# Early prefetch of the second quad's down-projection weights, with the related waits and the point where the residual is seeded

A Trainium2 kernel in raw Bass, reviewed for correctness before it was run.

## The reference

~~~python
import jax, jax.numpy as jnp
from jax import lax
import numpy as np
D_MODEL = 1024
BATCH = 1
SEQ = 256
DEPTH = 1
CONV_WIDTH = 512
CONV_KERNEL = 3
N_HEADS = 8
HEAD_DIM = 64
ATTN_WIDTH = N_HEADS * HEAD_DIM
MOBA_BLOCK = 256
MOBA_TOPK = 3
QUERY_CHUNK = 32
N_GROUPS = 4
EXPERTS_PER_GROUP = 8
N_EXPERTS = N_GROUPS * EXPERTS_PER_GROUP
EXPERT_TOPK = 2
D_EXPERT = 256
LN_EPS = 1e-5
IN_COLS = 3 * CONV_WIDTH + 3 * ATTN_WIDTH + 2 * D_MODEL
SPLITS = [CONV_WIDTH, 2 * CONV_WIDTH, 3 * CONV_WIDTH,
          3 * CONV_WIDTH + ATTN_WIDTH, 3 * CONV_WIDTH + 2 * ATTN_WIDTH,
          3 * CONV_WIDTH + 3 * ATTN_WIDTH, 3 * CONV_WIDTH + 3 * ATTN_WIDTH + D_MODEL]
kernel_name = 'hybrid_conv_moba_hmoe'
def layer_norm(x, g, b):
    xf = x.astype(jnp.float32)
    mu = jnp.mean(xf, axis=-1, keepdims=True)
    var = jnp.mean(jnp.square(xf - mu), axis=-1, keepdims=True)
    return ((xf - mu) * lax.rsqrt(var + LN_EPS) * g + b).astype(x.dtype)
def causal_depthwise_conv(u, w):
    return lax.conv_general_dilated(
        u, w[:, None, :].astype(u.dtype), window_strides=(1,),
        padding=[(CONV_KERNEL - 1, 0)], dimension_numbers=('NWC', 'WIO', 'NWC'),
        feature_group_count=u.shape[-1])
def alibi_slopes():
    return jnp.asarray(2.0 ** (-8.0 * np.arange(1, N_HEADS + 1) / N_HEADS), jnp.float32)
def moba_attention(q, k, v, slopes):
    nb_, h_, s_, hd = q.shape
    s_pad = -(-s_ // MOBA_BLOCK) * MOBA_BLOCK
    pad = ((0, 0), (0, 0), (0, s_pad - s_), (0, 0))
    nblk = s_pad // MOBA_BLOCK
    kb = jnp.pad(k, pad).reshape(nb_, h_, nblk, MOBA_BLOCK, hd)
    vb = jnp.pad(v, pad).reshape(nb_, h_, nblk, MOBA_BLOCK, hd)
    kmean = jnp.mean(kb, axis=3)
    topk = min(MOBA_TOPK, nblk)
    n_chunks = s_ // QUERY_CHUNK
    qc = q.reshape(nb_, h_, n_chunks, QUERY_CHUNK, hd).transpose(2, 0, 1, 3, 4)
    scale = HEAD_DIM ** -0.5
    bidx = jnp.arange(nb_)[:, None, None, None]
    hidx = jnp.arange(h_)[None, :, None, None]
    offs = jnp.arange(MOBA_BLOCK)
    blk_ids = jnp.arange(nblk)
    def chunk_step(args):
        ci, qi = args
        t = ci * QUERY_CHUNK + jnp.arange(QUERY_CHUNK)
        own = (ci * QUERY_CHUNK) // MOBA_BLOCK
        gate = jnp.einsum('bhqd,bhnd->bhqn', qi, kmean).astype(jnp.float32)
        gate = jnp.where(blk_ids < own, gate, -jnp.inf)
        _, sel = lax.top_k(gate, topk)
        sel_valid = sel < own
        k_sel = kb[bidx, hidx, sel]
        v_sel = vb[bidx, hidx, sel]
        pos_past = sel[..., None] * MOBA_BLOCK + offs
        s_past = jnp.einsum('bhqd,bhqnkd->bhqnk', qi, k_sel).astype(jnp.float32) * scale
        s_past = s_past - slopes[:, None, None, None] * (t[:, None, None] - pos_past)
        s_past = jnp.where(sel_valid[..., None], s_past, -jnp.inf)
        k_own = lax.dynamic_slice_in_dim(kb, own, 1, axis=2)[:, :, 0]
        v_own = lax.dynamic_slice_in_dim(vb, own, 1, axis=2)[:, :, 0]
        pos_own = own * MOBA_BLOCK + offs
        s_own = jnp.einsum('bhqd,bhkd->bhqk', qi, k_own).astype(jnp.float32) * scale
        s_own = s_own - slopes[:, None, None] * (t[:, None] - pos_own)
        s_own = jnp.where(pos_own <= t[:, None], s_own, -jnp.inf)
        scores = jnp.concatenate(
            [s_past.reshape(nb_, h_, QUERY_CHUNK, topk * MOBA_BLOCK), s_own], axis=-1)
        p = jax.nn.softmax(scores, axis=-1).astype(v.dtype)
        p_past = p[..., :topk * MOBA_BLOCK].reshape(nb_, h_, QUERY_CHUNK, topk, MOBA_BLOCK)
        p_own = p[..., topk * MOBA_BLOCK:]
        return (jnp.einsum('bhqnk,bhqnkd->bhqd', p_past, v_sel)
                + jnp.einsum('bhqk,bhkd->bhqd', p_own, v_own))
    out = lax.map(chunk_step, (jnp.arange(n_chunks), qc))
    return out.transpose(1, 2, 0, 3, 4).reshape(nb_, h_, s_, hd)
def hybrid_mixer(x, w_in, conv_w, w_out_conv, w_out_attn, w_o, slopes):
    nb_, s_, _ = x.shape
    proj = jnp.einsum('bsd,dc->bsc', x, w_in)
    c_b, c_c, c_x, q, k, v, g_a, g_b = jnp.split(proj, SPLITS, axis=-1)
    y_conv = jnp.einsum('bsc,cd->bsd', c_b * causal_depthwise_conv(c_c * c_x, conv_w), w_out_conv)
    heads = lambda z: z.reshape(nb_, s_, N_HEADS, HEAD_DIM).transpose(0, 2, 1, 3)
    o = moba_attention(heads(q), heads(k), heads(v), slopes)
    o = o.transpose(0, 2, 1, 3).reshape(nb_, s_, ATTN_WIDTH)
    y_attn = jnp.einsum('bsc,cd->bsd', o, w_out_attn)
    y = jax.nn.sigmoid(g_a) * y_conv + jax.nn.sigmoid(g_b) * y_attn
    return jnp.einsum('bsd,de->bse', y, w_o)
def hierarchical_moe(x, w_router_group, w_router_expert, w_gate, w_up, w_down):
    nb_, s_, d_ = x.shape
    xt = x.reshape(-1, d_)
    g_prob = jax.nn.softmax((xt @ w_router_group).astype(jnp.float32), axis=-1)
    g_top_p, g_top = lax.top_k(g_prob, 1)
    e_logits = (xt @ w_router_expert).astype(jnp.float32).reshape(-1, N_GROUPS, EXPERTS_PER_GROUP)
    e_in_group = jnp.take_along_axis(e_logits, g_top[:, :, None], axis=1)[:, 0]
    e_top_logit, e_top = lax.top_k(e_in_group, EXPERT_TOPK)
    gate = g_top_p * jax.nn.softmax(e_top_logit, axis=-1)
    expert_id = g_top * EXPERTS_PER_GROUP + e_top
    combine = jnp.sum(jax.nn.one_hot(expert_id, N_EXPERTS, dtype=jnp.float32)
                      * gate[..., None], axis=1)
    h = (jax.nn.silu(jnp.einsum('td,edf->tef', xt, w_gate))
         * jnp.einsum('td,edf->tef', xt, w_up)
         * combine[..., None].astype(x.dtype))
    return jnp.einsum('tef,efd->td', h, w_down).reshape(nb_, s_, d_)
def setup_inputs(seed: int = 0) -> dict:
    key = jax.random.key(seed)
    ks = jax.random.split(key, 16)
    beta = (8.0 * DEPTH) ** -0.25
    nrm = lambda k, shape, sc: jax.random.normal(k, shape, jnp.float32) * sc
    ones = lambda n: jnp.ones((n,), jnp.float32)
    col_scale = jnp.concatenate([
        ones(CONV_WIDTH), ones(CONV_WIDTH), beta * ones(CONV_WIDTH),
        ones(ATTN_WIDTH), ones(ATTN_WIDTH), beta * ones(ATTN_WIDTH), ones(2 * D_MODEL)])
    return {
        'x': nrm(ks[0], (BATCH, SEQ, D_MODEL), 1.0),
        'w_in': nrm(ks[1], (DEPTH, D_MODEL, IN_COLS), D_MODEL ** -0.5) * col_scale,
        'conv_w': nrm(ks[2], (DEPTH, CONV_KERNEL, CONV_WIDTH), CONV_KERNEL ** -0.5),
        'w_out_conv': nrm(ks[3], (DEPTH, CONV_WIDTH, D_MODEL), beta * CONV_WIDTH ** -0.5),
        'w_out_attn': nrm(ks[4], (DEPTH, ATTN_WIDTH, D_MODEL), beta * ATTN_WIDTH ** -0.5),
        'w_o': nrm(ks[5], (DEPTH, D_MODEL, D_MODEL), beta * D_MODEL ** -0.5),
        'ln1_g': 1.0 + nrm(ks[6], (DEPTH, D_MODEL), 0.02),
        'ln1_b': nrm(ks[7], (DEPTH, D_MODEL), 0.02),
        'w_router_group': nrm(ks[8], (DEPTH, D_MODEL, N_GROUPS), D_MODEL ** -0.5),
        'w_router_expert': nrm(ks[9], (DEPTH, D_MODEL, N_EXPERTS), D_MODEL ** -0.5),
        'w_gate': nrm(ks[10], (DEPTH, N_EXPERTS, D_MODEL, D_EXPERT), beta * D_MODEL ** -0.5),
        'w_up': nrm(ks[11], (DEPTH, N_EXPERTS, D_MODEL, D_EXPERT), beta * D_MODEL ** -0.5),
        'w_down': nrm(ks[12], (DEPTH, N_EXPERTS, D_EXPERT, D_MODEL), beta * D_EXPERT ** -0.5),
        'ln2_g': 1.0 + nrm(ks[13], (DEPTH, D_MODEL), 0.02),
        'ln2_b': nrm(ks[14], (DEPTH, D_MODEL), 0.02),
    }
def reference(x, w_in, conv_w, w_out_conv, w_out_attn, w_o, ln1_g, ln1_b,
              w_router_group, w_router_expert, w_gate, w_up, w_down, ln2_g, ln2_b):
    alpha = (2.0 * DEPTH) ** 0.25
    slopes = alibi_slopes()
    for l in range(DEPTH):
        mix = hybrid_mixer(x, w_in[l], conv_w[l], w_out_conv[l], w_out_attn[l], w_o[l], slopes)
        x = layer_norm(alpha * x + mix, ln1_g[l], ln1_b[l])
        ffn = hierarchical_moe(x, w_router_group[l], w_router_expert[l], w_gate[l], w_up[l], w_down[l])
        x = layer_norm(alpha * x + ffn, ln2_g[l], ln2_b[l])
    return x
_drawn_inputs = setup_inputs
def setup_inputs(seed=0):
    import zlib
    import numpy as np
    out = dict(_drawn_inputs(seed))
    spreads = {}
    factors = {'ln1_b': 2.755, 'ln2_g': 7.51, 'ln2_b': 7.873, 'ln1_g': 2.675}
    for name, (base, spread) in spreads.items():
        noise = np.random.default_rng([zlib.crc32(name.encode()), seed]).standard_normal(out[name].shape)
        drawn = base * np.exp(spread * noise) if base else spread * noise
        out[name] = __import__('jax').numpy.asarray(drawn.astype(out[name].dtype))
    for name, factor in factors.items():
        out[name] = (out[name] * factor).astype(out[name].dtype)
    return out
~~~

## The kernel before

This version passed the check below.

Parts that the change does not touch are left out, as marked.

~~~python
import numpy as np
import concourse.bass as bass
from concourse import mybir
from contextlib import ExitStack
F32 = mybir.dt.float32
F32R = mybir.dt.float32r
BF16 = mybir.dt.bfloat16
I32 = mybir.dt.int32
ALU = mybir.AluOpType
ACT = mybir.ActivationFunctionType
AX = mybir.AxisListType
P = 128
SEQ, DM = 256, 1024
TT = SEQ // P
KC = DM // P
CW, AW = 512, 512
CC = CW // P
NH, HD = 8, 64
NG, EPG, DE = 4, 8, 256
NE = NG * EPG
FC = DE // P
QE = 4
NQ = NE // QE
SLOTS = P // QE
NL = NG + NE
EPS = 1e-5
ALPHA = 2.0 ** 0.25
SCALE = HD ** -0.5
MASKED = -1e30
MAX_ROUNDS = NQ + TT * SEQ // SLOTS
N_CONSTS = 12
N_SMALL = 16 * 7
FAR = 1e6
COL_B, COL_C, COL_X, COL_Q, COL_K, COL_V = (CW * i for i in range(6))
COL_GA = 3 * CW + 3 * AW
COL_GB = COL_GA + DM
GRP = 2 * P
NRAW, NSPL = 2, 4
HALF = 512
X1_PARTS = TT
Y_PIECES = ((4, 0, HALF), (5, HALF, HALF + HALF // 2), (6, HALF + HALF // 2, DM))
NY = len(Y_PIECES)
WARM_X, WARM_UNIT, WARM_NORM = 8, 8, 4
WARM_ROUND = 4, 3
WARM_LAST = 4
WARM_ROUTE = 14
KHALF = KC // 2
def hybrid_block(nc, x, w_in, conv_w, w_out_conv, w_out_attn, w_o, ln1_g, ln1_b,
                 w_router_group, w_router_expert, w_gate, w_up, w_down, ln2_g, ln2_b, out):
    x_v = x[0, :, :].rearrange("(t p) d -> p t d", p=P)
    out_v = out[0, :, :].rearrange("(t p) d -> p t d", p=P)
    win_v = w_in[0, :, :].rearrange("(p k) c -> p k c", k=KC)
    wc_v = w_out_conv[0, :, :].rearrange("(j p) d -> p j d", p=P)
    wa_v = w_out_attn[0, :, :].rearrange("(j p) d -> p j d", p=P)
    wo_v = w_o[0, :, :].rearrange("(j p) d -> p j d", p=P)
    convw_v = conv_w[0, :, :].rearrange("i (j p) -> p j i", p=P)
    gcol_v = ln1_g[0, :].rearrange("(p k) -> p k", k=KC)
    bcol_v = ln1_b[0, :].rearrange("(p k) -> p k", k=KC)
    wrg_v = w_router_group[0, :, :].rearrange("(p k) g -> p k g", k=KC)
    wre_v = w_router_expert[0, :, :].rearrange("(p k) e -> p k e", k=KC)
    wg_v = w_gate[0, :, :, :].rearrange("e (p k) f -> p e k f", k=KC)
    wu_v = w_up[0, :, :, :].rearrange("e (p k) f -> p e k f", k=KC)
    wd_v = w_down[0, :, :, :].rearrange("e (p j) d -> p e j d", j=FC)
    ctx = ExitStack()
    with ctx:
        def sb(name, shape, dt=F32, where=ctx):
            return where.enter_context(nc.sbuf_tensor(name, shape, dt))
        def sem(name):
            return ctx.enter_context(nc.semaphore(name))
        x1_scope = ExitStack()
        x1 = sb("x1", [P, TT, DM], where=x1_scope)
        x1_scope.close()
        dn_x_scope = ExitStack()
        dn_x = sb("dn_x", [P, FC, DM], where=dn_x_scope)
        dn_x_scope.close()
        x1n = sb("x1n", [P, TT, DM])
        pick_scope = ExitStack()
        wr = sb("wr", [P, KC, 2 * NL], where=pick_scope)
        pick_scope.close()
        pick = sb("pick", [P, TT, QE, SLOTS])
        pickw = sb("pickw", [P, TT, QE, SLOTS])
        rank = sb("rank", [P, TT, NE])
        convw = sb("convw", [P, CC, 3])
        ident = sb("ident", [P, P])
        alpha_i = sb("alpha_i", [P, P])
# ... lines 86 to 108 left out
        round_id = sb("round_id", [P, MAX_ROUNDS + 1])
        passed = sb("passed", [P, MAX_ROUNDS + 1, NQ])
        quad_f = sb("quad_f", [P, MAX_ROUNDS + 1])
        comb = sb("comb", [P, TT, NE])
# ... lines 113 to 127 left out
        dn_scope.close()
        dn = sb("dn", [P, QE, FC, DM])
        mix_scope = ExitStack()
        xh = sb("xh", [P, KC, SEQ], F32R, mix_scope)
# ... lines 132 to 141 left out
        dn_z_scope = ExitStack()
        dn_z = sb("dn_z", [P, FC, DM], where=dn_z_scope)
        dn_z_scope.close()
        lng = sb("lng", [P, DM])
        lnb = sb("lnb", [P, DM])
        o_scope = ExitStack()
        oh = sb("oh", [P, CC, SEQ], F32R, o_scope)
        ol = sb("ol", [P, CC, SEQ], F32R, o_scope)
        o_scope.close()
        x1T_scope = ExitStack()
        x1T = sb("x1T", [P, KC, SEQ], where=x1T_scope)
        x1T_scope.close()
        dn_o_scope = ExitStack()
        dn_o = sb("dn_o", [P, FC, DM], where=dn_o_scope)
        dn_o_scope.close()
        ln_row = sb("ln_row", [P, 2, DM])
        y_scope = ExitStack()
        yh = sb("yh", [P, 2, SEQ], F32R, y_scope)
        yl = sb("yl", [P, 2, SEQ], F32R, y_scope)
        y_scope.close()
        xg_scope = ExitStack()
        xg = sb("xg", [P, KC, P], where=xg_scope)
        xg_scope.close()
        ys = sb("ys", [P, DM])
        sig_scope = ExitStack()
        sig = sb("sig", [P, 2, 2 * SEQ], where=sig_scope)
        sig_scope.close()
        rt_scope = ExitStack()
        rt = sb("rt", [P, 13, TT, NL], where=rt_scope)
        rt_scope.close()
        put = sb("put", [P, SEQ])
        sg = sb("sg", [P, DE])
        hs = sb("hs", [P, DE])
        hT = sb("hT", [P, FC, P])
        yt_scope = ExitStack()
        yt = sb("yt", [P, 2, SEQ], where=yt_scope)
        yt_scope.close()
        x1p = sb("x1p", [P, TT, KC, P])
        bank = [ctx.enter_context(nc.psum_tensor(f"bank{i}", [P, HALF], F32)) for i in range(8)]
        gu = [gu0, gu1]
        dn_early = [dn_z, dn_o, dn_x]
        NE_EARLY = len(dn_early)
        result = gu0[:, 0, 0, :, :].rearrange("p k c -> p (k c)").rearrange("p (t d) -> p t d", t=TT)
        e_in, e_out = (rt[:, i, :, 0:NG + 1] for i in (11, 12))
        x_in = sem("x_in")
        small_in = sem("small_in")
        raw_in = [sem(f"raw_in{i}") for i in range(NRAW)]
        ln_in = sem("ln_in")
        gu_in = [sem(f"gu_in{i}") for i in range(2)]
        dn_in = [sem(f"dn_in{i}") for i in range(2)]
        gate2_in = sem("gate2_in")
        dn_early_in = sem("dn_early_in")
        ln_row_done = sem("ln_row_done")
        ln2_in = sem("ln2_in")
        ln2_done = sem("ln2_done")
        dn_cols_in = [sem(f"dn_cols_in{i}") for i in range(NY)]
        last_gu_in = [[sem(f"last_gu_in{c}{e}") for e in range(QE)] for c in range(2)]
        out_done = sem("out_done")
        ident_done = sem("ident_done")
        consts = sem("consts")
        pool_link = sem("pool_link")
        xT_ps = sem("xT_ps")
        xh_done = sem("xh_done")
        xl_done = sem("xl_done")
        hi_done = sem("hi_done")
        lo_done = sem("lo_done")
        unit_done = sem("unit_done")
        evac_a = sem("evac_a")
        evac_v = sem("evac_v")
        score_ps = sem("score_ps")
        score_sb = sem("score_sb")
        exp_done = sem("exp_done")
        prob_done = sem("prob_done")
        pT_ps = sem("pT_ps")
        pT_done = sem("pT_done")
        pv_ps = sem("pv_ps")
        oh_done = sem("oh_done")
        ol_done = sem("ol_done")
        z_done = sem("z_done")
        zh_done = sem("zh_done")
        zl_done = sem("zl_done")
        sig_done = sem("sig_done")
# ... lines 224 to 269 left out
        NA = len(phase_a)
        PB = NA + len(lead)
        JP = KC // 2
        START = {"q": COL_Q, "k": COL_K, "v": COL_V, "cc": COL_C, "cx": COL_X, "cb": COL_B,
# ... lines 274 to 277 left out
        UNITS = 2 * len(sequence)
        U0 = 2 * PB
        UPJ = 8
        UA = 12
        assert U0 % NSPL == 0 and PB % NRAW == 0 and UPJ % NSPL == 0
        def unit(n):
            return sequence[n // 2][0], 2 * sequence[n // 2][1] + n % 2
        def evacuated(n):
            mine = ("q", "k", "v", "cc")
            on_act = unit(n)[0] in mine
            return on_act, sum((unit(m)[0] in mine) == on_act for m in range(n + 1))
        block = ctx.enter_context(nc.Block())
        @block.sync
        def _(sp):
            def load_pair(slot, kind, idx):
# ... lines 293 to 299 left out
                elif kind == "ca":
                    sp.dma_start(dst[:, 0:CC, :], wc_v[:, :, bass.ds(idx * GRP, GRP)]).then_inc(s, 16)
                    sp.dma_start(dst[:, CC:KC, :], wa_v[:, :, bass.ds(idx * GRP, GRP)]).then_inc(s, 16)
                else:
                    for i in range(2):
                        sp.dma_start(dst[:, :, i * P:(i + 1) * P],
                                     wo_v[:, bass.ds(idx * 2 + i, 1), :].rearrange(
                                         "p a (k c) -> p (a k) c", k=KC)).then_inc(s, 16)
            def load_gu(h, q, experts=range(QE), parts=range(2)):
                for c in parts:
                    for e in experts:
                        sp.dma_start(gu[h][:, e, c, :, :],
                                     (wg_v, wu_v)[c][:, bass.ds(q * QE + e, 1), :, :]).then_inc(gu_in[h], 16)
            def load_dn_one(q, e):
                sp.dma_start(dn[:, bass.ds(e, 1), :, :],
                             wd_v[:, bass.ds(q * QE + e, 1), :, :]).then_inc(dn_in[q % 2], 16)
            def load_dn(q):
                for e in range(QE):
                    load_dn_one(q, e)
            def load_dn_cols(i, q):
                _, lo, hi = Y_PIECES[i]
                for e in range(QE):
                    sp.dma_start(dn[:, e, :, lo:hi], wd_v[:, q * QE + e, :, lo:hi]).then_inc(dn_cols_in[i], 16)
            def load_last_gu(c):
                for e in range(QE):
                    sp.dma_start(gu[(NQ - 1) % 2][:, e, c, :, :],
                                 (wg_v, wu_v)[c][:, (NQ - 1) * QE + e, :, :]).then_inc(last_gu_in[c][e], 16)
            for t in range(TT):
                sp.dma_start(x1[:, t, :], x_v[:, t, :]).then_inc(x_in, 16)
            ahead = [(e, c) for e in range(QE) for c in range(2)]
            for n in range(PB):
                if n >= NRAW:
                    sp.wait_ge(lo_done, 2 * (n - NRAW + 1))
                load_pair(n % NRAW, *sequence[n])
                if n == 1:
                    for dst, src in ((wr[:, :, 0:NG], wrg_v), (wr[:, :, NG:NL], wre_v),
                                     (gcol[:, :], gcol_v), (bcol[:, :], bcol_v),
                                     (convw[:, :, 0], convw_v[:, :, 0]), (convw[:, :, 1], convw_v[:, :, 1]),
                                     (convw[:, :, 2], convw_v[:, :, 2])):
                        sp.dma_start(dst, src, allow_slow_non_contiguous=True).then_inc(small_in, 16)
                if n >= NRAW and n % 3 != 1 and ahead:
                    e, c = ahead.pop(0)
                    sp.dma_start(gu0[:, e, c, :, :], (wg_v, wu_v)[c][:, e, :, :]).then_inc(gu_in[0], 16)
            assert not ahead
            with sp.Fori(0, JP - 1) as j:
                for i, (kind, idx) in enumerate((("ca", j), ("ga", j + 1), ("gb", j + 1), ("wo", j))):
                    sp.wait_ge(lo_done, UPJ * j + 2 * (PB + i - NRAW + 1))
                    load_pair((PB + i) % NRAW, kind, idx)
                    if i == 1:
                        sp.wait_ge(pv_ps, CC)
                        sp.wait_ge(zl_done, CC)
                        load_dn_one(0, j)
            for n in range(len(sequence) - 2, len(sequence)):
                sp.wait_ge(lo_done, 2 * (n - NRAW + 1))
                load_pair(n % NRAW, *sequence[n])
            load_dn_one(0, QE - 1)
            def load_dn_early(i):
                sp.dma_start(dn_early[i][:, :, :], wd_v[:, QE + i, :, :]).then_inc(dn_early_in, 16)
            sp.wait_ge(unit_done, UNITS - 6)
            load_gu(1, 1, [0])
            sp.wait_ge(lo_done, UNITS)
            load_gu(1, 1, [1])
            sp.wait_ge(unit_done, UNITS - 2)
            load_gu(1, 1, [2, 3], parts=[0])
            load_dn_early(0)
            sp.wait_ge(acc_done, 2 * TT)
            load_gu(1, 1, [2, 3], parts=[1])
            sp.wait_ge(logit_ps, 1)
            load_dn_early(1)
            sp.wait_ge(x1p_done, TT)
            load_dn_early(2)
            sp.wait_ge(rounds_done, 1)
            def through(q):
                return sp.value_load(bounds[0:1, bass.ds(q, 1)], min_val=1, max_val=MAX_ROUNDS)
            over = through(1)
            for i in range(2):
                ks = slice(i * KHALF, (i + 1) * KHALF)
                sp.wait_ge(gate_ps[i], over)
                for e in range(QE):
                    sp.dma_start(gu0[:, e, 0, ks, :], wg_v[:, 2 * QE + e, ks, :]).then_inc(gate2_in, 16)
            sp.wait_ge(gu_ps, over)
            load_gu(0, 2, parts=[1])
            sp.wait_ge(y_ps, NY * over)
            for e in range(NE_EARLY, QE):
                load_dn_one(1, e)
            for e in range(NE_EARLY):
                load_dn_one(2, e)
            sp.wait_ge(gu_ps, through(2))
            load_gu(1, 3, parts=[0])
            sp.wait_ge(y_ps, NY * through(2))
            for e in range(NE_EARLY, QE):
                load_dn_one(2, e)
            for i, v in enumerate((ln1_g, ln1_b)):
                sp.dma_start(ln_row[0:1, i, :], v[0:1, :]).then_inc(ln_in, 16)
            load_gu(1, 3, parts=[1])
            sp.wait_ge(y_ps, NY * through(3))
            load_dn(3)
            for q in range(4, NQ - 1):
                sp.wait_ge(gu_ps, through(q - 1))
                load_gu(q % 2, q)
                sp.wait_ge(y_ps, NY * through(q))
                load_dn(q)
            sp.wait_ge(gu_ps, through(NQ - 2))
            for c in range(2):
                load_last_gu(c)
            sp.wait_ge(y_ps, NY * through(NQ - 1))
            for i in range(NY):
                load_dn_cols(i, NQ - 1)
            for t in range(TT):
                for h in range(2):
                    cols = slice(h * HALF, (h + 1) * HALF)
                    if (t, h) == (TT - 1, 1):
                        sp.wait_ge(last_done, 1)
                    else:
                        sp.wait_ge(x1_done, X1_PARTS + 2 * t + h + 1)
                    sp.dma_start(out_v[:, t, cols], result[:, t, cols]).then_inc(out_done, 16)
            sp.wait_ge(out_done, 16 * 2 * TT)
        @block.gpsimd
        def _(pool):
            linked = [0]
            def link(ins):
                linked[0] += 1
                ins.then_inc(pool_link, 1)
                pool.wait_ge(pool_link, linked[0])
            def const(ins):
                ins.then_inc(consts, 1)
            link(pool.memset(ident[:, :], 0.0))
            pool.affine_select(out=ident[:, :], in_=ident[:, :], compare_op=ALU.not_equal, fill=1.0,
                               base=0, pattern=[[-1, P]], channel_multiplier=1).then_inc(ident_done, 1)
            link(pool.iota(dist[:, 0, :], pattern=[[1, P]], base=0, channel_multiplier=-1,
                           allow_small_or_imprecise_dtypes=True))
            link(pool.affine_select(out=dist[:, 0, :], in_=dist[:, 0, :], compare_op=ALU.is_ge,
# ... lines 432 to 465 left out
            for t in range(TT):
                into = x1n[:, t, :].rearrange("q (p k) -> q k p", k=KC)
                link(pool.tensor_tensor(into, x1p[:, t, :, :], by_chunk[0], ALU.mult))
                pool.tensor_tensor(into, into, by_chunk[1], ALU.add).then_inc(x1_done, 1)
# ... lines 470 to 490 left out
        def _(act):
            def high(n, j=None):
                pair, s, more = n // 2, n % NSPL, 0 if j is None else j
                if n % 2 == 0:
                    act.wait_ge(raw_in[pair % NRAW], more * 16 * UPJ // NRAW + 32 * (pair // NRAW + 1))
                if n >= NSPL:
                    by_pair = n % 2 == 0 and unit(n - NSPL)[0] == "v"
                    act.wait_ge(unit_done, more * UPJ + n - NSPL + 1 + by_pair)
                act.activation(wh[:, s, :].rearrange("p (k c) -> p k c", k=KC),
                               raw[:, pair % NRAW, :].rearrange("p (k c) -> p k c", k=KC)
                               [:, :, n % 2 * P:(n % 2 + 1) * P], ACT.Copy).then_inc(hi_done, 1)
            def attention(i):
                c = i // 3
                if i % 3 == 0 and 1 <= c <= CC:
                    for j in range(2):
                        act.wait_ge(pT_ps, 2 * (c - 1) + j + 1)
                        if c >= 2:
                            act.wait_ge(pv_ps, c - 1)
                        act.activation(pT[:, j, :, :],
                                       bank[2 + j][:, 0:3 * P].rearrange("p (b q) -> p b q", b=3),
                                       ACT.Copy).then_inc(pT_done, 1)
                if i % 3 == 0 and c < CC:
                    for j in range(2):
                        act.wait_ge(nmax_done, 2 * c + j + 1)
                        act.activation(sc[:, j, 0, :], sc[:, j, 0, :], ACT.Exp, bias=nmax[:, j, 0:1],
                                       accum_out=rsum[:, j, 0:1])
                        act.activation(sc[:, j, 1:3, :], sc[:, j, 1:3, :], ACT.Exp,
                                       bias=nmax[:, j, 1:2], accum_out=rsum[:, j, 1:2]
                                       ).then_inc(exp_done, 1)
                if i % 3 == 2 and 1 <= c <= CC:
                    act.wait_ge(pv_ps, c)
                    act.activation(oh[:, c - 1, :], bank[6 + (c - 1) % 2][:, 0:SEQ],
# ... lines 523 to 606 left out
            act.wait_ge(rounds_done, 1)
            last = act.value_load(bounds[0:1, NQ + 1:NQ + 2], min_val=NQ - 1, max_val=MAX_ROUNDS)
            act.wait_ge(pickw_done, TT)
            with act.Fori(0, last) as c:
# ... lines 611 to 617 left out
        def _(dve):
# ... lines 619 to 623 left out
            def low(n, j=None):
                pair, s, more = n // 2, n % NSPL, 0 if j is None else j
                dve.wait_ge(hi_done, more * UPJ + n + 1)
                dve.tensor_tensor(wl[:, s, :].rearrange("p (k c) -> p k c", k=KC),
# ... lines 628 to 631 left out
            def attention(i):
                c = i // 3
                if i % 3 == 0 and c < CC:
                    for j in range(2):
                        dve.wait_ge(score_ps, 2 * c + j + 1)
# ... lines 637 to 642 left out
                    for j in range(2):
                        dve.wait_ge(score_sb, 2 * c + j + 1)
                        dve.tensor_reduce(nmax[:, j, 0:1], sc[:, j, 0, :], AX.X, ALU.max, negate=True)
                        dve.tensor_reduce(nmax[:, j, 1:2], sc[:, j, 1:3, :], AX.XY, ALU.max,
                                          negate=True).then_inc(nmax_done, 1)
                if i % 3 == 1 and c < CC:
                    dve.wait_ge(exp_done, 2 * c + 2)
                    link(dve.reciprocal(rinv[:, :, :], rsum[:, :, :]))
                    for j in range(2):
                        dve.tensor_scalar(sc[:, j, 0, :], sc[:, j, 0, :], rinv[:, j, 0:1], None, ALU.mult)
                        dve.tensor_scalar(sc[:, j, 1:3, :], sc[:, j, 1:3, :], rinv[:, j, 1:2], None,
                                          ALU.mult).then_inc(prob_done, 1)
                if i % 3 == 2 and 1 <= c <= CC:
                    dve.wait_ge(oh_done, c)
                    dve.tensor_tensor(ol[:, c - 1, :], bank[6 + (c - 1) % 2][:, 0:SEQ],
# ... lines 658 to 748 left out
            def over(v, n):
                return v.unsqueeze(2).to_broadcast([P, TT, n])
            def first_max(v, key, n, top, eq, hot, scratch, op=ALU.is_equal):
                link(dve.tensor_reduce(top, v, AX.X, ALU.max))
# ... lines 753 to 783 left out
            link(dve.scalar_tensor_tensor(rank[:, :, :], ranks, FAR, chosen[:, :, :], ALU.add, ALU.mult))
            counts = bank[5][0:1, TT * NE:(TT + 1) * NE].rearrange("p (q e) -> p q e", q=NQ)
            rf, ri = rounds_f[0:1, :, :], rounds_i[0:1, 0, 0:NQ]
            dve.tensor_reduce(rf[:, 0, NQ:2 * NQ], counts, AX.X, ALU.max).then_inc(rank_read, 1)
            link(dve.tensor_scalar(rank[:, :, :], rank[:, :, :], -FAR, None, ALU.add))
            def pick_slots(quad):
# ... lines 790 to 794 left out
            pick_slots(0)
            link(dve.tensor_scalar(ri, rf[:, 0, NQ:2 * NQ], float(SLOTS - 1), None, ALU.add))
            link(dve.tensor_scalar(ri, ri, SLOTS.bit_length() - 1, None, ALU.logical_shift_right))
            link(dve.tensor_scalar(rf[:, 0, NQ:2 * NQ], ri, 1.0, None, ALU.max))
            for i in range(3):
                d = 1 << i
                link(dve.tensor_tensor(rf[:, i + 1, NQ:2 * NQ], rf[:, i, NQ:2 * NQ],
                                       rf[:, i, NQ - d:2 * NQ - d], ALU.add))
            n_c = MAX_ROUNDS + 1
            link(dve.tensor_tensor(passed[0:1, :, :], round_id[0:1, :].unsqueeze(2).to_broadcast([1, n_c, NQ]),
                                   rf[:, 3, NQ:2 * NQ].unsqueeze(1).to_broadcast([1, n_c, NQ]), ALU.is_ge))
            link(dve.tensor_reduce(quad_f[0:1, :], passed[0:1, :, :], AX.X, ALU.add))
            dve.tensor_scalar(quad_of[0:1, :], quad_f[0:1, :], float(NQ - 1), None, ALU.min)
            dve.tensor_scalar(bounds[0:1, NQ + 1:NQ + 2], rf[:, 3, 2 * NQ - 1:2 * NQ], -1.0, None, ALU.add)
            dve.tensor_copy(bounds[0:1, 0:NQ + 1], rf[:, 3, NQ - 1:2 * NQ]).then_inc(rounds_done, 1)
            def take_gathered(n):
                dve.wait_ge(xg_ps, 2 * n)
# ... lines 812 to 846 left out
            dve.wait_ge(rounds_done, 1)
            last = dve.value_load(bounds[0:1, NQ + 1:NQ + 2], min_val=NQ - 1, max_val=MAX_ROUNDS)
            with dve.Fori(0, last) as c:
                coming = dve.value_load(quad_of[0:1, bass.ds(c + 1, 1)], min_val=0, max_val=NQ - 1)
                compute(c, coming)
                take_gathered(c + 2)
                weigh_slots(c + 2, coming)
            compute(last, NQ - 1)
            first = 2 * TT + TT * NY * last
            for t in range(TT):
# ... lines 857 to 874 left out
        def _(pe):
            def low_words(n):
                s = n % NSPL
                return (wh[:, s, :].rearrange("p (k c) -> p k c", k=KC),
                        wl[:, s, :].rearrange("p (k c) -> p k c", k=KC))
            def product(dst, n, ks, high_in, low_in):
                h, l = low_words(n)
                for i, k in enumerate(ks):
                    if n == 0 and k % 2 == 0:
                        pe.wait_ge(xl_done, k // 2 + 1)
                    for w, v in ((h, high_in), (h, low_in), (l, high_in)):
                        mm = pe.matmul(dst, w[:, k, :], v[:, i, :], start=(i == 0 and w is h and v is high_in),
                                       stop=(i == len(ks) - 1 and w is l))
                return mm
            def seed(over_zeros):
                for t in range(TT):
                    for h in range(2):
                        mm = pe.matmul(bank[2 * t + h][:, :], alpha_i[:, :],
                                       (x1n if over_zeros else x1)[:, t, h * HALF:(h + 1) * HALF],
                                       start=not over_zeros, stop=True, skip_group_check=True)
                        if over_zeros:
                            mm.then_inc(added, 1)
            def attention(i):
                c = i // 3
                if i % 3 == 0 and 1 <= c <= CC:
                    d = c - 1
                    if d >= 1:
                        pe.wait_ge(pT_done, 2 * d)
                    for j in range(2):
# ... lines 904 to 906 left out
                        mm.then_inc(pT_ps, 1)
                if i % 3 == 0 and c < CC:
                    if c >= 1:
                        pe.wait_ge(score_sb, 2 * c)
# ... lines 911 to 913 left out
                    for j in range(2):
                        hp = slice(HD * j, HD * (j + 1))
                        pe.matmul(bank[j][:, P:3 * P], qT[hp, c, P:SEQ], kT[hp, c, :],
                                  start=True, stop=True).then_inc(score_ps, 1)
                if i % 3 == 2 and 1 <= c <= CC:
                    d = c - 1
                    pe.wait_ge(pT_done, 2 * d + 2)
# ... lines 921 to 943 left out
            for n in range(U0):
# ... lines 945 to 955 left out
                if n < 2 * NA:
                    if n >= 2:
                        on_act, count = evacuated(n - 2)
                        pe.wait_ge(evac_a if on_act else evac_v, count)
                    dst = bank[4 + n % 2][:, 0:SEQ]
                else:
                    on_act, count = evacuated(2 * NA - 1 - (n == 2 * NA))
                    if c < 2 and kind == "ga":
                        pe.wait_ge(evac_a if on_act else evac_v, count)
                    half = 0 if kind == "ga" else 1
                    dst = bank[4 + n % 2][:, half * SEQ:(half + 1) * SEQ]
                if kind == "v":
# ... lines 968 to 970 left out
                    for k in range(KC):
                        ws = slice(k * P, (k + 1) * P)
                        for v, w in ((xh, wh), (xh, wl), (xl, wh)):
                            mm = pe.matmul(dst, v[:, k, t * P:(t + 1) * P], w[:, s:s + 2, ws],
                                           start=(k == 0 and v is xh and w is wh),
                                           stop=(k == KC - 1 and v is xl))
                else:
                    mm = product(dst, n, range(KC), xh, xl)
                mm.then_inc(unit_done, 1)
# ... lines 980 to 1028 left out
            def logits(t, g):
                pe.wait_ge(bank_free[4 + 2 * t + g], 1)
                for k in range(g * KC // 2, (g + 1) * KC // 2):
                    mm = pe.matmul(bank[4][:, t * NL:(t + 1) * NL], x1T[:, k, t * P:(t + 1) * P],
                                   wr[:, k, 0:NL], start=(k == 0), stop=(k == KC - 1), skip_group_check=True)
                return mm
            pe.wait_ge(bias_read, 1)
            transpose_tile(0)
            transpose_tile(1)
            logits(0, 0)
            logits(0, 1)
            logits(1, 0)
            logits(1, 1).then_inc(logit_ps, 1)
            pe.wait_ge(moment_done, TT)
            for b in range(2 * TT):
                pe.matmul(bank[b][:, :], zeros_b[:, :],
                          zeros_b[:, :].unsqueeze(1).to_broadcast([P, HALF // P, P]),
                          start=True, stop=True, skip_group_check=True)
            stay_warm(WARM_ROUTE)
            pe.wait_ge(routed, 1)
            first, second = chosen[:, 0, :], chosen[:, 1, :]
            pe.matmul(bank[5][:, 0:NE], before[:, :], first, start=True, stop=True)
            pe.matmul(bank[5][:, NE:2 * NE], ones_b[:, :], first, start=True, stop=False)
            pe.matmul(bank[5][:, NE:2 * NE], before[:, :], second, start=False, stop=True)
            pe.matmul(bank[5][:, TT * NE:(TT + 1) * NE], ones_b[:, :], first, start=True, stop=False)
            pe.matmul(bank[5][:, TT * NE:(TT + 1) * NE], ones_b[:, :], second,
                      start=False, stop=True).then_inc(rank_ps, 1)
            def gather(c):
                pe.wait_ge(pick_done, 2 * c + 2)
                for k in range(KC):
                    for t in range(TT):
                        mm = pe.matmul(bank[4 + k // 4][:, (k % 4) * P:(k % 4 + 1) * P], x1p[:, t, k, :],
                                       pick[:, t, :, :].rearrange("p e s -> p (e s)"),
                                       start=(t == 0), stop=(t == TT - 1))
                    if k % 4 == 3:
                        mm.then_inc(xg_ps, 1)
            pe.wait_ge(rank_read, 1)
            pe.wait_ge(x1p_done, TT)
            gather(0)
            pe.wait_ge(rounds_done, 1)
            def dn_loaded(q):
                pe.wait_ge(dn_in[q % 2], 16 * (QE * (q // 2 + 1) - (NE_EARLY if q % 2 else 0)))
                if q == 1:
                    pe.wait_ge(dn_early_in, 16 * NE_EARLY)
            def dn_of(q, e):
                return dn_early[e] if q == 1 and e < NE_EARLY else dn[:, e, :, :]
            def quad(q, first, half, loads, last_quad):
                    w = gu[half]
                    end = pe.value_load(bounds[0:1, q + 1:q + 2], min_val=1, max_val=MAX_ROUNDS)
                    with pe.Fori(first, end) as c:
                        pe.wait_ge(bank_free[6], c + 1)
                        if not last_quad:
                            pe.wait_ge(gu_in[half], 16 * QE * (2 * loads - (half == 0 and loads > 1)))
                        if q == 2:
                            pe.wait_ge(gate2_in, 16 * QE * 2)
                        for part in range(2):
                            if last_quad:
                                pe.wait_ge(bank_free[7], c + 1)
                                for e in range(QE):
                                    pe.wait_ge(last_gu_in[part][e], 16)
                                    if part and e < QE - 1:
                                        stay_warm(WARM_LAST)
                            for k in range(KC):
                                if part == 0 and k < KC // 2:
                                    pe.wait_ge(xg_a, KC // 2 * c + k + 1)
                                elif part == 0:
                                    pe.wait_ge(xg_v, KC // 2 * c + k - KC // 2 + 1)
                                for e in range(QE):
                                    g = slice(SLOTS * e, SLOTS * (e + 1))
                                    mm = pe.matmul(bank[6 - part][g, 0:DE], xg[:, k, g],
                                                   w[:, e, part, k, :],
                                                   start=(k == 0), stop=(k == KC - 1), skip_group_check=True)
                                if part == 0 and k % KHALF == KHALF - 1:
                                    mm.then_inc(gate_ps[k // KHALF], 1)
                            if part == 1:
                                mm.then_inc(gu_ps, 1)
                        pe.wait_ge(bank_free[7], c + 1)
                        pe.wait_ge(pickw_done, 2 * c + 2)
                        for t in range(TT):
                            mm = pe.transpose(bank[7][:, SEQ + t * P:SEQ + (t + 1) * P],
                                              pickw[:, t, :, :].rearrange("p e s -> p (e s)"), ident[:, :])
                        mm.then_inc(put_ps, 1)
                        stay_warm(WARM_ROUND[0], 4)
                        pe.wait_ge(bank_free[6], c + 2)
                        pe.wait_ge(put_done, c + 1)
                        for j in range(FC):
                            mm = pe.transpose(bank[7][:, j * P:(j + 1) * P], hs[:, j::FC],
                                              ident[:, :])
                        mm.then_inc(hT_ps, 1)
                        stay_warm(WARM_ROUND[1], 4)
                        pe.wait_ge(bank_free[7], c + 2)
                        def down(i):
                            b, lo, hi = Y_PIECES[i]
                            if last_quad:
                                pe.wait_ge(dn_cols_in[i], QE * 16)
                            elif i == 0:
                                dn_loaded(q)
                            for j in range(FC):
                                for e in range(QE):
                                    g = slice(SLOTS * e, SLOTS * (e + 1))
                                    mm = pe.matmul(bank[b][g, 0:hi - lo], hT[:, j, g], dn_of(q, e)[:, j, lo:hi],
                                                   start=(j == 0), stop=(j == FC - 1))
                            mm.then_inc(y_ps, 1)
                        def scatter(i):
                            _, lo, hi = Y_PIECES[i]
                            pe.wait_ge(y_taken[i], c + 1)
                            for t in range(TT):
                                pe.matmul(bank[2 * t + lo // HALF][:, lo % HALF:lo % HALF + hi - lo],
                                          put[:, t * P:(t + 1) * P], ys[:, lo:hi], start=False, stop=True,
                                          skip_group_check=True).then_inc(added, 1)
                        down(0)
                        down(1)
                        if last_quad:
                            scatter(0)
                            down(2)
                        else:
                            down(2)
                            scatter(0)
                        scatter(1)
                        scatter(2)
                        gather(c + 1)
                    return end
            begin = 0
            for q in range(NQ):
                begin = quad(q, begin, q % 2, q // 2 + 1, q == NQ - 1)
                if q == NQ - 2:
                    pe.wait_ge(x1_done, X1_PARTS)
                    seed(True)
_INS = ['x', 'w_in', 'conv_w', 'w_out_conv', 'w_out_attn', 'w_o', 'ln1_g', 'ln1_b',
        'w_router_group', 'w_router_expert', 'w_gate', 'w_up', 'w_down', 'ln2_g', 'ln2_b']
def kernel(**inputs):
    import numpy as _np
    import concourse.bacc as _bacc
    from concourse import mybir as _mybir
    from concourse.bass_utils import run_bass_kernel_spmd as _run
    nc = _bacc.Bacc("TRN2", target_bir_lowering=False, num_devices=1)
    arrays, args = {}, []
    for name in _INS:
        a = _np.ascontiguousarray(inputs[name])
        arrays[f"in_{name}"] = a
        args.append(nc.dram_tensor(f"in_{name}", a.shape, _mybir.dt.from_np(a.dtype),
                                   kind="ExternalInput").ap())
    args.append(nc.dram_tensor("out_0", (1, SEQ, DM), _mybir.dt.float32, kind="ExternalOutput").ap())
    hybrid_block(nc, *args)
    r = _run(nc, [arrays], core_ids=[0])
    return r.results[0]["out_0"]
~~~

## The change

All four experts of quad 1 get their down-projection weights ahead of time. `x1n`, which receives its own contents only after quad 1, serves as the fourth early buffer beside `dn_z`, `dn_o` and `dn_x`. `dn` then goes straight from quad 0 to quad 2 with one `load_dn(2)`, and the semaphore arithmetic in `dn_loaded` becomes simpler. The alpha-scaled residual is seeded into the accumulators after quad 4 instead of quad 6, and the last quad issues fewer warm-up matmuls.

~~~diff
--- before.py
+++ after.py
@@ -41,9 +41,9 @@
 Y_PIECES = ((4, 0, HALF), (5, HALF, HALF + HALF // 2), (6, HALF + HALF // 2, DM))
 NY = len(Y_PIECES)
 WARM_X, WARM_UNIT, WARM_NORM = 8, 8, 4
 WARM_ROUND = 4, 3
-WARM_LAST = 4
+WARM_LAST = 2
 WARM_ROUTE = 14
 KHALF = KC // 2
 def hybrid_block(nc, x, w_in, conv_w, w_out_conv, w_out_attn, w_o, ln1_g, ln1_b,
                  w_router_group, w_router_expert, w_gate, w_up, w_down, ln2_g, ln2_b, out):
@@ -178,10 +178,10 @@
         yt_scope.close()
         x1p = sb("x1p", [P, TT, KC, P])
         bank = [ctx.enter_context(nc.psum_tensor(f"bank{i}", [P, HALF], F32)) for i in range(8)]
         gu = [gu0, gu1]
-        dn_early = [dn_z, dn_o, dn_x]
-        NE_EARLY = len(dn_early)
+        dn_early = [dn_z, dn_o, dn_x, x1n]
+        assert len(dn_early) == QE
         result = gu0[:, 0, 0, :, :].rearrange("p k c -> p (k c)").rearrange("p (t d) -> p t d", t=TT)
         e_in, e_out = (rt[:, i, :, 0:NG + 1] for i in (11, 12))
         x_in = sem("x_in")
         small_in = sem("small_in")
@@ -340,8 +340,11 @@
                 if n >= NRAW and n % 3 != 1 and ahead:
                     e, c = ahead.pop(0)
                     sp.dma_start(gu0[:, e, c, :, :], (wg_v, wu_v)[c][:, e, :, :]).then_inc(gu_in[0], 16)
             assert not ahead
+            def load_dn_early(i):
+                sp.dma_start(dn_early[i][:, :, :], wd_v[:, QE + i, :, :]).then_inc(dn_early_in, 16)
+            load_dn_early(QE - 1)
             with sp.Fori(0, JP - 1) as j:
                 for i, (kind, idx) in enumerate((("ca", j), ("ga", j + 1), ("gb", j + 1), ("wo", j))):
                     sp.wait_ge(lo_done, UPJ * j + 2 * (PB + i - NRAW + 1))
                     load_pair((PB + i) % NRAW, kind, idx)
@@ -352,10 +355,8 @@
             for n in range(len(sequence) - 2, len(sequence)):
                 sp.wait_ge(lo_done, 2 * (n - NRAW + 1))
                 load_pair(n % NRAW, *sequence[n])
             load_dn_one(0, QE - 1)
-            def load_dn_early(i):
-                sp.dma_start(dn_early[i][:, :, :], wd_v[:, QE + i, :, :]).then_inc(dn_early_in, 16)
             sp.wait_ge(unit_done, UNITS - 6)
             load_gu(1, 1, [0])
             sp.wait_ge(lo_done, UNITS)
             load_gu(1, 1, [1])
@@ -379,17 +380,12 @@
                     sp.dma_start(gu0[:, e, 0, ks, :], wg_v[:, 2 * QE + e, ks, :]).then_inc(gate2_in, 16)
             sp.wait_ge(gu_ps, over)
             load_gu(0, 2, parts=[1])
             sp.wait_ge(y_ps, NY * over)
-            for e in range(NE_EARLY, QE):
-                load_dn_one(1, e)
-            for e in range(NE_EARLY):
-                load_dn_one(2, e)
+            load_dn(2)
             sp.wait_ge(gu_ps, through(2))
             load_gu(1, 3, parts=[0])
             sp.wait_ge(y_ps, NY * through(2))
-            for e in range(NE_EARLY, QE):
-                load_dn_one(2, e)
             for i, v in enumerate((ln1_g, ln1_b)):
                 sp.dma_start(ln_row[0:1, i, :], v[0:1, :]).then_inc(ln_in, 16)
             load_gu(1, 3, parts=[1])
             sp.wait_ge(y_ps, NY * through(3))
@@ -1066,13 +1062,14 @@
             pe.wait_ge(x1p_done, TT)
             gather(0)
             pe.wait_ge(rounds_done, 1)
             def dn_loaded(q):
-                pe.wait_ge(dn_in[q % 2], 16 * (QE * (q // 2 + 1) - (NE_EARLY if q % 2 else 0)))
                 if q == 1:
-                    pe.wait_ge(dn_early_in, 16 * NE_EARLY)
+                    pe.wait_ge(dn_early_in, 16 * QE)
+                else:
+                    pe.wait_ge(dn_in[q % 2], 16 * QE * (q // 2 + 1 - q % 2))
             def dn_of(q, e):
-                return dn_early[e] if q == 1 and e < NE_EARLY else dn[:, e, :, :]
+                return dn_early[e] if q == 1 else dn[:, e, :, :]
             def quad(q, first, half, loads, last_quad):
                     w = gu[half]
                     end = pe.value_load(bounds[0:1, q + 1:q + 2], min_val=1, max_val=MAX_ROUNDS)
                     with pe.Fori(first, end) as c:
@@ -1150,9 +1147,9 @@
                     return end
             begin = 0
             for q in range(NQ):
                 begin = quad(q, begin, q % 2, q // 2 + 1, q == NQ - 1)
-                if q == NQ - 2:
+                if q == 4:
                     pe.wait_ge(x1_done, X1_PARTS)
                     seed(True)
 _INS = ['x', 'w_in', 'conv_w', 'w_out_conv', 'w_out_attn', 'w_o', 'ln1_g', 'ln1_b',
         'w_router_group', 'w_router_expert', 'w_gate', 'w_up', 'w_down', 'ln2_g', 'ln2_b']
~~~

## The check

The check is the build for the chip, then a run in the instruction-level simulator with its race detector on. The run must end, and the outputs must be finite and agree with the reference within bounds. The ways it can end:

A. it passes
B. a data race: two accesses to the same memory (SBUF, PSUM or DRAM) that nothing orders, a PSUM bank conflict among them
C. a semaphore race: a wait that different increments can meet, or an increment or clear that is not ordered with a wait and can change what the wait sees
D. deadlock or hang: instructions wait on each other for ever, whether the build finds the cycle, the simulator stops, or the run times out
E. NaN or inf turns up in an output or on the way
F. wrong values: finite, but they differ from the reference by more than the check allows
G. a read of memory that was never written or still holds another tile's data, or an access out of bounds
H. the build refuses the kernel: no space, an operand or instruction that the hardware rules do not allow, or a check of the builder such as low-precision accumulation
I. the chip stops the program with an error

## The review, before the run

**Where `x1n` lives (least trusted).** The allocations read:

- `x1 = sb("x1", [P, TT, DM], where=x1_scope)` followed by `x1_scope.close()`
- `dn_x = sb("dn_x", [P, FC, DM], where=dn_x_scope)` followed by `dn_x_scope.close()`
- `x1n = sb("x1n", [P, TT, DM])`

Closing a scope frees its bytes for the next allocation, and the file uses this throughout. `wr` takes 8·72·4 = 2304 bytes. `pick`, `pickw` and `rank` after it take 1024 + 1024 + 256 = 2304. `dn_z` takes 8192 bytes, and `lng` plus `lnb` take 2·4096.

`x1`, `dn_x` and `x1n` are 8192 bytes each and start at the same address, so they are one buffer with three names. Space confirms that sharing is needed: `gu0`, `gu1` and `dn` alone take 160 KiB of a partition.

**Early load against the input x.** `load_dn_early(QE - 1)` now follows the `PB` loop with no wait of its own.
- The `ahead` list of 8 items, with its assert, and the six projection kinds fit PB = 14 and U0 = 28.
- The last wait before the load is `lo_done >= 2 * (13 - 2 + 1)` = 24, so `low(23)` is done.
- Through `hi_done` and the `NSPL` wait in `high`, that proves only `unit_done >= 20`.
- The first `seed` form reads `x1` as `alpha_i @ x1` into banks 0 to 3 with `start=True`. Attention uses those banks for scores and transposed probabilities, so this seed must follow attention. With UA = 12, attention appears to run to about unit 26.

The DMA write is therefore unordered with the PE reads of `x1`. No PE wait on `dn_early_in` comes before `dn_loaded(1)`, and no SP wait covers the seed.

**`x1` afterwards.** The old code put `load_dn_early(2)` behind `x1p_done`, because the `x1` bytes stay in use through LN1 until `x1p` is built. The new load skips that protection.

**Two early loads into one place.** `load_dn_early(2)` fills `dn_x` and `load_dn_early(3)` filled `x1n`, at the same address. SP never waits on `dn_early_in` between them. The Trainium skill's page "DMA: Bandwidth & Descriptors" says the same queue or engine does not order two DMAs, and only the completion semaphore does. Even if they landed in order, `dn_of(1, 2)` and `dn_of(1, 3)` would both read expert 6's weights. Without a detector the result would be finite and wrong.

**Later write of `x1n` by Pool: safe.** `by_chunk` appears to be made from `lng` and `lnb`, whose rows are loaded after `y_ps >= NY * through(2)`, the end of quad 1. Pool cannot overwrite the quad 1 weights too soon.

**Semaphore counts: safe.**
- `dn_early_in`: four loads give 64, and `16 * QE` = 64.
- `dn_in[0]`: q = 0 waits for 64, q = 2 for 128, q = 4 for 192. Each quad issues four loads.
- `dn_in[1]`: q = 3 waits 64·(1 + 1 − 1) = 64, q = 5 waits 128. Quad 1 no longer increments it.
- Quad 7 uses `dn_cols_in`, which is unchanged.

**`dn` reuse: safe.** `load_dn(2)` waits `y_ps >= NY * over`, so quad 0 has finished reading, and quad 1 no longer touches `dn`.

**Seed at `q == 4`: safe.** Pool's `x1_done` needs `ln_row`, whose load is gated on quad 1, and nothing that comes after quad 4, so nothing cycles. The seed still adds 2·TT to `added` before the last quad, and `first` still counts them. It accumulates over the zeroed banks with `start=False`.

**`WARM_LAST = 2`: safe.** Only the number of warm-up matmuls changes.

**Shapes and dtype: safe.** `x1n` is [128, 2, 1024] F32, the shape `dn_early` needs because FC = TT = 2. Everything is written before it is read, so NaN is unlikely.

The first detectable failure is the unordered DMA write over `x1`. Wrong values would follow if the detector did not see through the shared address.

Chances: A 3%, B 88%, C 1%, D 1%, E 1%, F 4%, G 1%, H 1%, I 0%.

Forecast: B

## The result

The version read memory that it had not written, or went out of bounds.

~~~text
RuntimeError: Attempt to read data for sbuf tensor x1 (id: 6) accessed memory that's potentially conflicting with
  - x1n (line 67, 
~~~

## The repair

A later version passed the same check. Against the failing version:

~~~diff
--- before.py
+++ after.py
@@ -173,20 +173,20 @@
         sg = sb("sg", [P, DE])
         hs = sb("hs", [P, DE])
         hT = sb("hT", [P, FC, P])
         yt_scope = ExitStack()
         yt = sb("yt", [P, 2, SEQ], where=yt_scope)
         yt_scope.close()
         x1p = sb("x1p", [P, TT, KC, P])
         bank = [ctx.enter_context(nc.psum_tensor(f"bank{i}", [P, HALF], F32)) for i in range(8)]
         gu = [gu0, gu1]
-        dn_early = [dn_z, dn_o, dn_x, x1n]
-        assert len(dn_early) == QE
+        dn_early = [dn_z, dn_o, dn_x]
+        NE_EARLY = len(dn_early)
         result = gu0[:, 0, 0, :, :].rearrange("p k c -> p (k c)").rearrange("p (t d) -> p t d", t=TT)
         e_in, e_out = (rt[:, i, :, 0:NG + 1] for i in (11, 12))
         x_in = sem("x_in")
         small_in = sem("small_in")
         raw_in = [sem(f"raw_in{i}") for i in range(NRAW)]
         ln_in = sem("ln_in")
         gu_in = [sem(f"gu_in{i}") for i in range(2)]
         dn_in = [sem(f"dn_in{i}") for i in range(2)]
         gate2_in = sem("gate2_in")
@@ -335,33 +335,32 @@
                     for dst, src in ((wr[:, :, 0:NG], wrg_v), (wr[:, :, NG:NL], wre_v),
                                      (gcol[:, :], gcol_v), (bcol[:, :], bcol_v),
                                      (convw[:, :, 0], convw_v[:, :, 0]), (convw[:, :, 1], convw_v[:, :, 1]),
                                      (convw[:, :, 2], convw_v[:, :, 2])):
                         sp.dma_start(dst, src, allow_slow_non_contiguous=True).then_inc(small_in, 16)
                 if n >= NRAW and n % 3 != 1 and ahead:
                     e, c = ahead.pop(0)
                     sp.dma_start(gu0[:, e, c, :, :], (wg_v, wu_v)[c][:, e, :, :]).then_inc(gu_in[0], 16)
             assert not ahead
-            def load_dn_early(i):
-                sp.dma_start(dn_early[i][:, :, :], wd_v[:, QE + i, :, :]).then_inc(dn_early_in, 16)
-            load_dn_early(QE - 1)
             with sp.Fori(0, JP - 1) as j:
                 for i, (kind, idx) in enumerate((("ca", j), ("ga", j + 1), ("gb", j + 1), ("wo", j))):
                     sp.wait_ge(lo_done, UPJ * j + 2 * (PB + i - NRAW + 1))
                     load_pair((PB + i) % NRAW, kind, idx)
                     if i == 1:
                         sp.wait_ge(pv_ps, CC)
                         sp.wait_ge(zl_done, CC)
                         load_dn_one(0, j)
             for n in range(len(sequence) - 2, len(sequence)):
                 sp.wait_ge(lo_done, 2 * (n - NRAW + 1))
                 load_pair(n % NRAW, *sequence[n])
             load_dn_one(0, QE - 1)
+            def load_dn_early(i):
+                sp.dma_start(dn_early[i][:, :, :], wd_v[:, QE + i, :, :]).then_inc(dn_early_in, 16)
             sp.wait_ge(unit_done, UNITS - 6)
             load_gu(1, 1, [0])
             sp.wait_ge(lo_done, UNITS)
             load_gu(1, 1, [1])
             sp.wait_ge(unit_done, UNITS - 2)
             load_gu(1, 1, [2, 3], parts=[0])
             load_dn_early(0)
             sp.wait_ge(acc_done, 2 * TT)
             load_gu(1, 1, [2, 3], parts=[1])
@@ -375,22 +374,27 @@
             over = through(1)
             for i in range(2):
                 ks = slice(i * KHALF, (i + 1) * KHALF)
                 sp.wait_ge(gate_ps[i], over)
                 for e in range(QE):
                     sp.dma_start(gu0[:, e, 0, ks, :], wg_v[:, 2 * QE + e, ks, :]).then_inc(gate2_in, 16)
             sp.wait_ge(gu_ps, over)
             load_gu(0, 2, parts=[1])
             sp.wait_ge(y_ps, NY * over)
-            load_dn(2)
+            for e in range(NE_EARLY, QE):
+                load_dn_one(1, e)
+            for e in range(NE_EARLY):
+                load_dn_one(2, e)
             sp.wait_ge(gu_ps, through(2))
             load_gu(1, 3, parts=[0])
             sp.wait_ge(y_ps, NY * through(2))
+            for e in range(NE_EARLY, QE):
+                load_dn_one(2, e)
             for i, v in enumerate((ln1_g, ln1_b)):
                 sp.dma_start(ln_row[0:1, i, :], v[0:1, :]).then_inc(ln_in, 16)
             load_gu(1, 3, parts=[1])
             sp.wait_ge(y_ps, NY * through(3))
             load_dn(3)
             for q in range(4, NQ - 1):
                 sp.wait_ge(gu_ps, through(q - 1))
                 load_gu(q % 2, q)
                 sp.wait_ge(y_ps, NY * through(q))
@@ -1057,24 +1061,23 @@
                                        pick[:, t, :, :].rearrange("p e s -> p (e s)"),
                                        start=(t == 0), stop=(t == TT - 1))
                     if k % 4 == 3:
                         mm.then_inc(xg_ps, 1)
             pe.wait_ge(rank_read, 1)
             pe.wait_ge(x1p_done, TT)
             gather(0)
             pe.wait_ge(rounds_done, 1)
             def dn_loaded(q):
+                pe.wait_ge(dn_in[q % 2], 16 * (QE * (q // 2 + 1) - (NE_EARLY if q % 2 else 0)))
                 if q == 1:
-                    pe.wait_ge(dn_early_in, 16 * QE)
-                else:
-                    pe.wait_ge(dn_in[q % 2], 16 * QE * (q // 2 + 1 - q % 2))
+                    pe.wait_ge(dn_early_in, 16 * NE_EARLY)
             def dn_of(q, e):
-                return dn_early[e] if q == 1 else dn[:, e, :, :]
+                return dn_early[e] if q == 1 and e < NE_EARLY else dn[:, e, :, :]
             def quad(q, first, half, loads, last_quad):
                     w = gu[half]
                     end = pe.value_load(bounds[0:1, q + 1:q + 2], min_val=1, max_val=MAX_ROUNDS)
                     with pe.Fori(first, end) as c:
                         pe.wait_ge(bank_free[6], c + 1)
                         if not last_quad:
                             pe.wait_ge(gu_in[half], 16 * QE * (2 * loads - (half == 0 and loads > 1)))
                         if q == 2:
                             pe.wait_ge(gate2_in, 16 * QE * 2)
~~~

## Which parts matter

Each of these was run through the same check:

- only the part of the repair at lines 182 to 183 (from `dn_early = [dn_z, dn_o, dn_x, x1n]`) of the failing version: was refused by the build ("IndexError: list index out of range /   line 1169, in kernel: hybrid_block(nc, *args) /   line 290, in hybrid_block: @block.sync")
- only the part of the repair at lines 359 to 359 (from `sp.wait_ge(unit_done, UNITS - 6)`) of the failing version: read memory that it had not written, or went out of bounds, as before
- the repair without its part at lines 344 to 346 (from `def load_dn_early(i):`) of the failing version: was refused by the build ("IndexError: list index out of range /   line 1175, in kernel: hybrid_block(nc, *args) /   line 290, in hybrid_block: @block.sync")
- the repair without its part at lines 384 to 384 (from `load_dn(2)`) of the failing version: deadlocked ("DeadlockException: Deadlock detected! / simulate(): machine quiescent with 10 timeline(s) still parked — deadlock: /   core 0 I-1356: parked on SemWait { wait: SyncWait { sync_type: semaphore, id: 198, ant_name: Some("y_ps"), wait_mode: sem_ge_reg, wait_value: None, wait_reg: Some("DVE_tmp_1353") }, receive_overhead_ns: 7 }")
- the repair without its part at lines 388 to 388 (from `for i, v in enumerate((ln1_g, ln1_b)):`) of the failing version: deadlocked ("DeadlockException: Deadlock detected! / simulate(): machine quiescent with 47 timeline(s) still parked — deadlock: /   core 0 I-1355: parked on SemWait { wait: SyncWait { sync_type: semaphore, id: 198, ant_name: Some("y_ps"), wait_mode: sem_ge_reg, wait_value: None, wait_reg: Some("DVE_tmp_1352") }, receive_overhead_ns: 7 }")
- the repair without its part at lines 1066 to 1071 (from `if q == 1:`) of the failing version: was refused by the build ("IndexError: list index out of range /   line 1154, in _: begin = quad(q, begin, q % 2, q // 2 + 1, q == NQ - 1) /   line 1140, in quad: down(0)")

## Why

**The fault.** Two lines combine.

- `dn_early = [dn_z, dn_o, dn_x, x1n]` makes `x1n` the fourth prefetch buffer.
- `load_dn_early(QE - 1)` issues its DMA right after the `PB` loop.

`x1` is allocated and its scope is closed at once. `dn_x` follows in the same way, and then comes `x1n`. Each is 2·1024 F32 values, or 8192 bytes per partition. The tool message confirms that `x1` and `x1n` share memory. Its "line 67" is the `return` inside the helper `sb`, through which these buffers are allocated. It is not the line that caused the fault.

**Order of events.** SP's last wait before the new DMA is in the `PB` loop. With PB = 14 it is `lo_done >= 2 * (13 - 2 + 1)` = 24, which counts split weight pieces and does not wait for the later reads of `x1`.

The DMA then writes `w_down` of expert QE + 3 = 7 through the name `x1n`. The input x is still needed after that point: the first form of `seed` reads `x1` to put alpha·x into banks 0 to 3. The version before held back `load_dn_early(2)`, the load into the buffer allocated next after `x1`, until `x1p_done`.

When the simulator met a read of `x1` whose bytes now belonged to `x1n`, it refused it with "accessed memory that's potentially conflicting with". Bytes that still hold another tensor's data are case G.

**What removes it.** The repair takes `x1n` out of `dn_early` and deletes the early call. Expert 7's weights go back to `load_dn_one(1, e)` into `dn`, after `y_ps >= NY * over`. Nothing then writes over `x1` early. This cures the fault and does not just quiet the check, at the price of the fourth prefetch.

**What the runs of parts decide.**

- Restoring only the later definition of `load_dn_early` fails as before. That part only adds a second definition; the early call is still there.
- Shortening the list alone, keeping the early call, or keeping the new `dn_of` each gives an IndexError, because something still asks for `dn_early[3]`.
- Keeping `load_dn(2)` deadlocks by count. In quad 1, PE waits for `dn_in[1]` ≥ 16·(4 − 3) = 16. The only remaining increments come from `load_dn(3)` and later, which SP places behind `y_ps >= NY * through(2)`, the end of quad 1.
- Leaving out the last `load_dn_one(2, e)` gives `dn_in[0]` only 64 + 48 = 112 where quad 2 needs 128.

The last two are faults of a partial repair, in which loads and waits no longer match. They say nothing against the failing version's counts. The edits `WARM_LAST = 2` and `if q == 4:` stay in the repaired version, which passed, so they are not involved.

**Not settled.**

- The message names no instruction, so which read of `x1` tripped is open. The call of the first `seed` is among the lines left out.
- No run moves only the call. Placing it behind `x1p_done` (not run) would spare `x1`. By the same allocation pattern, though, `dn_x` and `x1n` also share bytes, so experts 6 and 7 would still collide.
- The message is cut off after `x1n`, so it does not show whether `dn_x` was listed.

## On a chip

Yes, by the code: the DMA puts expert 7's weights over the input x, no shown wait orders it after the later reads of `x1`, and a read that comes after it would take weights for x and give finite wrong values without an error. The shared address rests on the tool message. That a DMA engine waits on no semaphore itself, so that any wait for those reads must be made by the issuing sequencer before dispatch, rests on the Trainium skill's page "DMA: Bandwidth & Descriptors". No chip run is shown.

## The review in hindsight

The review named the cause: `x1` and `x1n` at one address, and `load_dn_early(QE - 1)` issued with no wait that covers the later reads of `x1`. It chose the wrong letter, giving B 88% and G 1%.

The step that went wrong is "The first detectable failure is the unordered DMA write over `x1`." It assumed that the race detector is the first check to see shared bytes. The three buffers are separate named tensors, and here the simulator refused a read of bytes that belonged to another tensor. The write through `x1n` followed by the refused read through `x1` meets that check whether or not anything orders the two.

"Everything is written before it is read" was said against NaN; the review did not ask, for G, whose data the bytes held at the read. The review's own dates pointed to G: the load is issued after `lo_done` reaches 24, while it placed the seed after attention, which it put at about unit 26.

The clearing of the seed at `q == 4` and of `WARM_LAST` holds up: the two edits survive in the version that passed. The semaphore counts agree on a recount, but the repair restores the old ones and no run tests the new ones. The collision of `dn_x` with `x1n` follows from the same allocation pattern, but no run shows it.

## What to carry to other kernels

When a change gives a buffer a second use, list every other name allocated over the same bytes and find the reads and writes under each name that must come before the new contents. The new write must be ordered after they have completed, for example by a wait, and later writers of those bytes after the last read of the new contents has completed. In this run a read through an older name, after a write through a newer one, was refused as a read of another tensor's data, so where the write is likely to come first, weigh that failure before a race. When such a prefetch is taken back, restore loads and waits together: two partial repairs here deadlocked because their counts no longer matched.
